# A change to a kernel

A Trainium2 kernel in raw Bass. Each change is traced through the code before it is run; then its result is given, and at the end why.

## The inputs

From the reference program:

~~~python
D_MODEL = 1024
BATCH = 1
SEQ = 256
DEPTH = 1
GLA_HEADS = 4
GLA_DK = 64
GLA_DV = 128
GLA_GATE_RANK = 16
GLA_GATE_TEMP = 16.0
GLA_CHUNK = 64
SWA_HEADS = 8
SWA_KV_HEADS = 2
SWA_HEAD_DIM = 64
SWA_WINDOW = 128
SWA_BLOCK = 128
PEER_HEADS = 8
PEER_N_KEYS = 128
PEER_N_EXPERTS = PEER_N_KEYS * PEER_N_KEYS
PEER_QUERY_DIM = 256
PEER_TOPK = 16
PEER_TOKEN_BLOCK = 128
RMS_EPS = 1e-6
GLA_QK_WIDTH = GLA_HEADS * GLA_DK
GLA_WIDTH = GLA_HEADS * GLA_DV
SWA_WIDTH = SWA_HEADS * SWA_HEAD_DIM
SWA_KV_WIDTH = SWA_KV_HEADS * SWA_HEAD_DIM
MIX_WIDTH = GLA_WIDTH + SWA_WIDTH
IN_WIDTH = 2 * GLA_QK_WIDTH + GLA_WIDTH + GLA_GATE_RANK + GLA_WIDTH + SWA_WIDTH + 2 * SWA_KV_WIDTH
DEPTH_2 = 2
N_HEADS = 8
HEAD_DIM = D_MODEL // N_HEADS
Q_LORA = 256
KV_LORA = 128
IDX_HEADS = 8
IDX_DIM = 64
IDX_TOPK_MAX = 256
N_KV_GROUPS = 2
HEADS_PER_GROUP = N_HEADS // N_KV_GROUPS
CMP_LEN = 32
CMP_STRIDE = 16
CMP_HID = 256
SLC_BLK = 64
N_SLC_MAX = 16
WIN = 512
D_FF = 4 * D_MODEL
Q_BLK = 128
def setup_inputs(seed=0):
    out = dict(first_inputs(seed))
    for name, value in second_inputs(seed + 1).items():
        if name != "x":
            out[name + "_2"] = value
    return out
def setup_inputs(seed=0):
    import zlib
    import numpy as np
    out = dict(_drawn_inputs(seed))
    spreads = {}
    factors = {'norm2_g': 3.291,
     'b_gla_alpha': 2.944,
     'gla_norm_g': 3.818,
     'swa_norm_g': 3.269,
     'g_attn_2': 2.708,
     'g_mlp_2': 15.709,
     'a_g_q_lat_2': 3.11,
     'a_g_kv_lat_2': 8.0,
     'a_g_k_idx_2': 3.164,
     'g_kv_shared_2': 200.0,
     'cmp_pos_k_2': 28.37,
     'g_final_2': 175.449,
     'cmp_pos_v_2': 64.0}
    for name, (base, spread) in spreads.items():
        noise = np.random.default_rng([zlib.crc32(name.encode()), seed]).standard_normal(out[name].shape)
        drawn = base * np.exp(spread * noise) if base else spread * noise
        out[name] = __import__('jax').numpy.asarray(drawn.astype(out[name].dtype))
    for name, factor in factors.items():
        out[name] = (out[name] * factor).astype(out[name].dtype)
    return out
~~~

## The kernel

This version passes the check below. Parts that the changes do not touch are left out, as marked.

~~~python
from contextlib import ExitStack
import concourse.bass as bass
from concourse import mybir
ALU = mybir.AluOpType
ACT = mybir.ActivationFunctionType
F32 = mybir.dt.float32
BF16 = mybir.dt.bfloat16
F32R = mybir.dt.float32r
U32 = mybir.dt.uint32
I32 = mybir.dt.int32
AX = mybir.AxisListType.X
P = 128
T = 256
TT = T // P
D = 1024
C = D // P
EPS = 1e-6
NEG = -1e30
RING = 4
# ... lines 20 to 24 left out
SH, SD = 8, 64
PH, NKEY, TOPK = 8, 128, 16
NH, HD = 8, 128
IH, IDIM, ITOP = 8, 64, 64
QL = 256
NB = 32
CL, CS, NCMP = 32, 16, 15
HID = 256
FF = 4096
# ... lines 34 to 37 left out
SLOT, _n = {}, 0
for _name, _k in _COUNTS:
    SLOT[_name] = _n
# ... lines 41 to 48 left out
USE, _n = {}, 0
for _name, _k in _USES:
    USE[_name] = _n
# ... lines 52 to 66 left out
BODY = 8
# ... lines 68 to 75 left out
NORMS = ["n1", "gla", "swa", "n2", "fin", "attn0", "lat", "mlp0", "attn1", "mlp1", "fin2"]
NORM = {n: i + 1 for i, n in enumerate(NORMS)}
SQUARED = {n: i + 1 for i, n in enumerate(n for n in NORMS if n not in ("mlp0", "attn1", "mlp1"))}
def attention_units():
    units = [("swa", tt, j + 4 * half, 0, True, True) for tt in range(TT) for j in range(4) for half in range(2)]
# ... lines 81 to 84 left out
SPAN = {k: (min(i for i, u in enumerate(UNITS) if u[0] == k), 1 + max(i for i, u in enumerate(UNITS) if u[0] == k))
# ... lines 86 to 89 left out
SEMS = """inputs_loaded consts_made casts_made c_silu ada_used chain_dve chain_act chain_pool slots_used evacs alr_psum
alr_copied z_psum squares sums roots normed la_parts ex_ready ex_done gla_ops kl_psum kl_copied gla_scores
gla_scores_masked state_psum states_ready intra_psum inter_psum intra_copied gla_o_ready gla_done att_scored
att_biased att_max att_exp att_normed att_transposed att_copied att_pv att_out peer_scored peer_copied
peer_read split_hi split_lo split_lo_pool x_hi x_split raw_hi raw_lo raw_sq sum_ready x_chunks slice_hi slice_lo act_hi gate_logits gates_exp lists_ready
lists_psum lists_copied ones_set onehots products combined weighted acc_copied turned acc_done x_ready widx_psum
# ... lines 96 to 103 stand in the diff
        def sb(name, shape, dt=F32, offset=None):
            size = {F32: 4, F32R: 4, BF16: 2}[dt]
            for k in shape[1:]:
                size *= k
            assert offset is not None or place["next"] + size <= nc.sbuf_usable_end
            if offset is None:
                offset = place["next"]
                place["next"] += -(-size // 64) * 64
            where[name] = offset
            return nc.alloc_sbuf_tensor_at(name, shape, dt, offset=offset)
        where = {}
        s = {n: ctx.enter_context(nc.semaphore(n)) for n in SEMS}
        slot_full = [ctx.enter_context(nc.semaphore(f"slot_full{k}")) for k in range(RING)]
        ada_full = [ctx.enter_context(nc.semaphore(f"ada_full{k}")) for k in range(ARING)]
        ring = sb("ring", [P, RING, D])
        ring_lo = sb("ring_lo", [P, RING, D], F32R, where["ring"])
        ring_hi = sb("ring_hi", [P, 2, D], F32R)
        big = sb("big", [P, NKEY, T])
        XT = sb("XT", [P, C, T])
        Xh, Xl = sb("Xh", [P, C, T], F32R), sb("Xl", [P, C, T], F32R)
        scr = sb("scr", [P, 2 * D])
        sq = sb("sq", [P, C, T])
# ... lines 126 to 128 left out
        ident = sb("ident", [P, P])
# ... lines 130 to 134 left out
        eps = sb("eps", [P, 1])
        stats = sb("stats", [P, 16])
        sinks = sb("sinks", [P, SH])
# ... lines 138 to 150 left out
            elif len(dims) == 4:
                v = v.rearrange("p (a b c d) -> p a b c d", b=dims[1], c=dims[2], d=dims[3])
            return v
        vh = sb("vh", [P, 2, T], F32R, where["sq"])
        vl = sb("vl", [P, 2, T], F32R, where["sq"] + 2 * T * 4)
        X2h, X2l = sb("X2h", [P, C, T], F32R, where["scr"]), sb("X2l", [P, C, T], F32R, where["tk"])
# ... lines 157 to 162 stand in the diff
            at["back"] += n
            return sb(name, [P, *dims], F32R, offset)[:, :, :]
        HTf = area("front", C, T)
        keysT = area("front", 2 * P)
        brow = area("front", NH, BROW)
        early = brow.rearrange("p a b -> p (a b)")
        Rg, Psw = early[:, 0:D], early[:, D:D + 4 * 288].rearrange("p (a b) -> p a b", b=288)
        aring = area("front", ARING, D)
        cs = area("front", D)
# ... lines 172 to 225 left out
        act_h, act_l = area_r("act_h", 4, T), area_r("act_l", 4, T)
        pacc = ctx.enter_context(nc.psum_tensor("pacc", [P, C, T], F32))
        paccf = pacc[:, :, :].rearrange("p a b -> p (a b)")
# ... lines 229 to 235 left out
        def column(name, i=0):
            return cols[:, COL[name] + i:COL[name] + i + 1]
# ... lines 238 to 257 left out
        def tick(g, per_round, base):
            return base if g is None else g * per_round + base
        halves = (slice(0, 512), slice(512, D))
        def split_high(act, name, k, g=None):
            n = SLOT[name] + k
            act.wait_ge(slot_full[n % RING], tick(g, BODY // RING * 16, 16 * (n // RING + 1)))
            act.wait_ge(s["slots_used"], tick(g, BODY, n - 1))
            for half in halves:
                nc.scalar.activation(ring_hi[:, n % 2, half], ring[:, n % RING, half], ACT.Copy).then_inc(s["split_hi"], 1)
        def split_low(eng, api, name, k, g=None):
            n = SLOT[name] + k
            for j, half in enumerate(halves):
                eng.wait_ge(s["split_hi"], tick(g, 2 * BODY, 2 * (SPLIT[name] + k) + j + 1))
                api.tensor_tensor(ring_lo[:, n % RING, half], ring[:, n % RING, half],
                                  ring_hi[:, n % 2, half], ALU.subtract).then_inc(s[LOW[name][0]], 1)
        block = ctx.enter_context(nc.Block())
        @block.sync
        def _(sp):
            for k in range(RING):
                sp.dma_start(ring[:, k, :], weights_d[k, :, :]).then_inc(slot_full[k], 16)
            with sp.Fori(1, NSLOT // RING) as g:
                for k in range(RING):
# ... lines 280 to 288 stand in the diff
            def step(ins):
                n[0] += 1
                ins.then_inc(s["chain_pool"], 1)
                pool.wait_ge(s["chain_pool"], n[0])
            for k in range(ARING):
                pool.dma_start(aring[:, k, :], ada_d[k, :, :]).then_inc(ada_full[k], 16)
            step(nc.gpsimd.memset(ident[:, :], 0.0))
            step(nc.gpsimd.memset(mask64, 1.0))
            step(nc.gpsimd.affine_select(out=ident[:, :], in_=ident[:, :], compare_op=ALU.not_equal, fill=1.0, base=0,
                                         pattern=[[-1, P]], channel_multiplier=1))
            for half in range(2):
                m = mask64[half * 64:half * 64 + 64, :]
# ... lines 301 to 317 left out
            pool.wait_ge(s["slots_used"], SLOT["peer_q"])
# ... lines 319 to 323 left out
            pool.wait_ge(s["x_ready"], 2)
# ... lines 325 to 328 left out
            pool.dma_start(small, small_d[:, :, 16:48]).then_inc(s["bias_loaded"], 16)
# ... lines 330 to 340 left out
            def add_squares(name):
                for c in range(1, C):
                    pool.wait_ge(s["raw_sq"], RAW[name] + c + 1)
                    last = nc.gpsimd.tensor_tensor(ssum, sq[:, 0, :] if c == 1 else ssum, sq[:, c, :], ALU.add)
# ... lines 345 to 348 left out
            for tt in range(TT):
                n_key = (tt + 1) * P
                pool.wait_ge(s["rel_added"], NH * (tt + 1))
                if tt:
                    pool.wait_ge(s["causal_done"], tt)
                nc.gpsimd.affine_select(out=score[:, tt, 0:n_key], in_=score[:, tt, 0:n_key], compare_op=ALU.is_ge,
                                        fill=NEG, base=tt * P, pattern=[[-1, n_key]],
# ... lines 356 to 361 stand in the diff
            def wait_slot(n):
                pe.wait_ge(slot_full[n % RING], 16 * (n // RING + 1))
            def project(n, e, rhs):
                wait_slot(n)
                if e >= 2:
                    pe.wait_ge(s["evacs"], e - 1)
# ... lines 368 to 370 left out
                last.then_inc(s["slots_used"], 1)
            def project_tokens(n, e, lhs):
                wait_slot(n)
                pe.wait_ge(s["evacs"], e - 1)
# ... lines 375 to 378 left out
                last.then_inc(s["slots_used"], 1)
            def norm_sum(k, chunks=C):
                pe.wait_ge(s["squares"], SQUARED[k])
                for c in range(chunks):
                    last = mm(pn[:, 0:T], ones[:, :], sq[:, c, :], start=(c == 0), stop=(c == chunks - 1))
                last.then_inc(s["sums"], 1)
            def split_ready(name, k, half, g):
                sem, before = LOW[name]
                pe.wait_ge(s[sem], tick(g, 2 * BODY, 2 * (before + k) + half + 1))
# ... lines 388 to 391 left out
            def up_slot(name, k, e, g, per_round, x=None, xs=(Xh, Xl)):
                n = SLOT[name] + k
                pe.wait_ge(s["evacs"], tick(g, per_round, e - 1))
                for c in range(C):
                    if c % 4 == 0:
                        split_ready(name, k, c // 4, g)
                        if x is not None:
                            pe.wait_ge(s["x_split"], 2 * XSPLIT[x] + c // 4 + 1)
                    last = three(entry(e), n, slice(c * P, (c + 1) * P), xs[0][:, c, :], xs[1][:, c, :], c == 0, c == C - 1)
                last.then_inc(s["slots_used"], 1)
            def raw_slot(name, between):
                n, (xh, xl) = SLOT[name], raw_x[name]
                pe.wait_ge(s["evacs"], USE[name] - 1)
# ... lines 405 to 410 left out
                last.then_inc(s["slots_used"], 1)
            def one_sum(name):
                pe.wait_ge(s["sum_ready"], ("mlp0", "mlp1").index(name) + 1)
# ... lines 414 to 419 left out
            def down_slot(name, k, xh, xl, g):
                n = SLOT[name] + k
                for m in range(C):
                    if m % 4 == 0:
                        split_ready(name, k, m // 4, g)
                    last = three(pacc[:, m, :], n, slice(m * P, (m + 1) * P), xh, xl, False, False)
                last.then_inc(s["slots_used"], 1)
            def token_slot(name, k, xh, xl, g):
                n = SLOT[name] + k
                for half, w in enumerate(halves):
                    split_ready(name, k, half, g)
                    for tt in range(TT):
                        out = paccf[:, tt * D + half * 512:tt * D + (half + 1) * 512]
                        rows = slice(tt * P, (tt + 1) * P)
                        mm(out, xh[:, rows], ring_hi[:, n % 2, w], start=False, stop=False, skip_group_check=True)
                        mm(out, xl[:, rows], ring_hi[:, n % 2, w], start=False, stop=False, skip_group_check=True)
                        last = mm(out, xh[:, rows], ring_lo[:, n % RING, w], start=False, stop=False, skip_group_check=True)
                last.then_inc(s["slots_used"], 1)
# ... lines 438 to 445 left out
            def attend(kind, query, keys, values, extra=None):
# ... lines 447 to 461 left out
                def products(u):
# ... lines 463 to 466 left out
                    rows, per_key = values(u)
# ... lines 468 to 491 left out
            pe.wait_ge(s["normed"], NORM["n1"])
# ... lines 493 to 509 left out
            for h in range(GH):
                for c in range(NCHUNK):
                    for i in range(NSUB):
                        rows = slice((c % 2) * 64, (c % 2) * 64 + 64)
# ... lines 514 to 525 left out
            for c in range(3):
                for h in range(GH):
                    rows = slice((c % 2) * 64, (c % 2) * 64 + 64)
# ... lines 529 to 533 left out
            for h in range(GH):
                for c in range(NCHUNK):
                    rows = slice((c % 2) * 64, (c % 2) * 64 + 64)
# ... lines 537 to 547 left out
            pe.wait_ge(s["squares"], SQUARED["gla"])
            pe.wait_ge(s["intra_copied"], 1)
            mm(pm[:, :], ones[:, :], sq[:, 0:2, :], start=True, stop=True)
            mm(pn[:, :], ones[:, :], sq[:, 2:4, :], start=True, stop=True).then_inc(s["sums"], 1)
            pe.wait_ge(s["roots"], NORM["gla"])
# ... lines 553 to 564 left out
            pe.wait_ge(s["normed"], NORM["swa"])
# ... lines 566 to 568 left out
            pe.wait_ge(s["normed"], NORM["n2"])
            def key_scores(i):
                pe.wait_ge(s["evacs"], USE["peer_q"] + i + 1)
# ... lines 572 to 592 left out
            with pe.Fori(GATED_FROM // BODY, (GATED_FROM + GROUPS) // BODY) as g:
                for k in range(BODY):
                    up_slot("peer_u", k, USE["peer_u"] + k, g, BODY)
                    pe.wait_ge(s["onehots"], tick(g, BODY, k - GATED_FROM + 1))
                    pe.wait_ge(s["combined"], tick(g, BODY, k - GATED_FROM + 1))
# ... lines 598 to 605 left out
            def open_acc():
                for b in range(2 * 4):
                    last = mm(paccf[:, b * T:(b + 1) * T], zeros[:, 0:P], zeros[:, :], start=(b % 2 == 0), stop=False,
                              skip_group_check=True)
                return last
            def close_acc():
                for b in range(2 * 4):
                    last = mm(paccf[:, b * T:(b + 1) * T], zeros[:, 0:P], zeros[:, :], start=False, stop=True,
                              skip_group_check=True)
                last.then_inc(s["acc_done"], 1)
# ... lines 616 to 626 left out
            pe.wait_ge(s["normed"], NORM["attn0"])
# ... lines 628 to 635 left out
            pe.wait_ge(s["squares"], SQUARED["lat"])
# ... lines 637 to 639 left out
            mm(pm[:, :], ones[:, :], sq[:, 2:4, :], start=True, stop=True).then_inc(s["sums"], 1)
            pe.wait_ge(s["normed"], NORM["lat"])
            for i in range(2):
# ... lines 643 to 648 left out
                last.then_inc(s["slots_used"], 1)
            n, e = SLOT["q_idx"], USE["q_idx"]
            wait_slot(n)
            pe.wait_ge(s["evacs"], e)
# ... lines 653 to 656 left out
            last.then_inc(s["slots_used"], 1)
# ... lines 658 to 663 left out
            for h in range(NH):
                last = mm(pacc[:, h, :], slot(n)[:, h * P:(h + 1) * P], qT[:, h, :], start=True, stop=True)
            last.then_inc(s["slots_used"], 1)
            pe.wait_ge(s["evacs"], e + 2)
            pe.wait_ge(s["ckv_copied"], 1)
            for i in range(TT * IH):
                tt, h = i // IH, i % IH
                rows = slice((h % 2) * 64, (h % 2) * 64 + 64)
                if i >= 4:
                    pe.wait_ge(s["rel_relu"], i - 3)
                mm(score_psum(i)[:, 0:(tt + 1) * P], qi[rows, h // 2, tt * P:(tt + 1) * P], ki[rows, 0:(tt + 1) * P],
# ... lines 675 to 677 left out
            attend("dsa", lambda u: qa[:, UNITS[u][2], UNITS[u][1] * P:(UNITS[u][1] + 1) * P],
                   lambda u: ckv[:, 0:keys_of(u)], lambda u: (slice(0, P), [ckvT[:, k, :] for k in range(TT)]))
            pe.wait_ge(s["att_out"], OUTNO[SPAN["dsa"][1] - 1] + 1)
            n = SLOT["uv"]
            wait_slot(n)
            for h in range(NH):
                last = mm(pacc[:, h, :], slot(n)[:, h * P:(h + 1) * P], oT[:, h, :], start=True, stop=True)
# ... lines 685 to 707 stand in the diff
            for i in range(1, 8):
                up_slot("kv", i, USE["kv"] + i, None, 0)
            pe.wait_ge(s["hs_ready"], C)
            for i in range(8, 12):
                project_tokens(SLOT["kv"] + i, USE["kv"] + i, HS)
            pe.wait_ge(s["windows_ready"], 1)
            for kv in range(2):
                for i in range(8):
                    n = SLOT[("w1k", "w1v")[kv]] + i
# ... lines 717 to 720 left out
                    last.then_inc(s["slots_used"], 1)
            pe.wait_ge(s["hid_gelu"], 2)
            for kv in range(2):
                for j in range(2):
                    last = nc.tensor.transpose(paccf[:, (2 * kv + j) * 32:(2 * kv + j) * 32 + 2 * NCMP],
                                               hgelu[0:2 * NCMP, kv, j * P:(j + 1) * P],
                                               ident[0:2 * NCMP, 0:2 * NCMP])
# ... lines 728 to 737 left out
            last.then_inc(s["slots_used"], 1)
# ... lines 739 to 746 left out
            pe.wait_ge(s["evacs"], USE["b_o"])
# ... lines 748 to 754 left out
            for tt in range(TT):
                last = nc.tensor.transpose(pm[:, tt * P:(tt + 1) * P],
                                           cP[:, tt * NH:(tt + 1) * NH, :], ident[:, :])
            last.then_inc(s["cmp_t"], 1)
            pe.wait_ge(s["cmp_t_copied"], 1)
            def nsa_keys(u):
                _, tt, h, b = UNITS[u][:4]
                return KV[:, (4, 8)[b] + h // 4, 0:keys_of(u)]
            def nsa_values(u):
                _, tt, h, b = UNITS[u][:4]
                return slice(0, P), [KV[:, (6, 10)[b] + h // 4, k * P:(k + 1) * P] for k in range(TT)]
            attend("nsa", lambda u: qT[:, UNITS[u][2], UNITS[u][1] * P:(UNITS[u][1] + 1) * P], nsa_keys, nsa_values,
                   lambda u: (vcz[:, UNITS[u][2], :], pcT[:, UNITS[u][1], :]))
            pe.wait_ge(s["att_out"], OUTNO[SPAN["nsa"][1] - 1] + 1)
# ... lines 769 to 775 stand in the diff
            def step(ins):
                n[0] += 1
                ins.then_inc(s["chain_act"], 1)
                act.wait_ge(s["chain_act"], n[0])
            def f(out, in_, func, **k):
                return nc.scalar.activation(out, in_, func, **k)
            def squares(src, dst):
                f(dst, src, ACT.Square).then_inc(s["squares"], 1)
            def root(k, width=D):
                act.wait_ge(s["sums"], k)
                f(R[:, 0:T], pn[:, 0:T], ACT.Sqrt, scale=1.0 / width, bias=eps[:, 0:1]).then_inc(s["roots"], 1)
            def raw_high(name, c):
                col, at0 = raw_gain[name]
                f(raw_x[name][0][:, c, :], XT[:, c, :], ACT.Copy, scale=column(col, at0 + c)).then_inc(s["raw_hi"], 1)
            def raw_square(name, c):
                f(sq[:, c, :], XT[:, c, :], ACT.Square).then_inc(s["raw_sq"], 1)
            def x_high(x, j):
                f(Xh[:, 4 * j:4 * j + 4, :], x, ACT.Copy).then_inc(s["x_hi"], 1)
# ... lines 794 to 796 left out
            def evac(n_slot, dst, src, **k):
                act.wait_ge(s["slots_used"], n_slot + 1)
                f(dst, src, k.pop("func", ACT.Copy), **k).then_inc(s["evacs"], 1)
            def attend(kind, out_of):
                u0, u1 = SPAN[kind]
                Sx, Px, PTx = (Ssw, Psw, PTsw) if kind == "swa" else (Sb, Pb, PTb)
                def exps(u):
# ... lines 804 to 807 left out
                    f(Px[:, u % 4, 0:wid], Sx[:, u % 4, 0:wid], ACT.Exp, bias=stats[:, u % 4:u % 4 + 1],
                      accum_out=stats[:, 4 + u % 4:5 + u % 4]).then_inc(s["att_exp"], 1)
# ... lines 810 to 815 left out
                def outs(u):
                    if UNITS[u][5]:
                        rows, dst = out_of(u)
# ... lines 819 to 851 left out
            f(zln, zab, ACT.Ln, bias=ones[:, 0:1]).then_inc(s["la_parts"], 1)
# ... lines 853 to 876 left out
            f(kp, kp, ACT.Exp, scale=inv).then_inc(s["ex_done"], 1)
            act.wait_ge(s["kl_psum"], 1)
            f(klT, paccf[:, 512:1024].rearrange("p (a b c) -> p a b c", a=HP, b=TT), ACT.Copy).then_inc(s["kl_copied"], 1)
# ... lines 880 to 886 left out
            act.wait_ge(s["sums"], NORM["gla"])
            act.wait_ge(s["row_stored"], 16)
            f(Rg[:, 0:512], pm[:, :], ACT.Sqrt, scale=1.0 / GV, bias=eps[:, 0:1])
            f(Rg[:, 512:1024], pn[:, :], ACT.Sqrt, scale=1.0 / GV, bias=eps[:, 0:1]).then_inc(s["roots"], 1)
# ... lines 891 to 901 left out
            act.wait_ge(s["normed"], NORM["swa"])
# ... lines 903 to 906 left out
            act.wait_ge(s["x_ready"], 1)
# ... lines 908 to 910 left out
            act.wait_ge(s["normed"], NORM["n2"])
# ... lines 912 to 929 left out
            def expert_tile(k, g=None):
                act.wait_ge(s["slots_used"], tick(g, BODY, SLOT["peer_u"] + k + 1))
                dst = big[:, k, :] if g is None else big[:, bass.ds(g * BODY + k, 1), :]
                f(dst, entry(USE["peer_u"] + k), ACT.Gelu).then_inc(s["evacs"], 1)
            def gated_tile(k, place, g=None):
                act.wait_ge(s["slots_used"], tick(g, BODY, SLOT["peer_u"] + k + 1))
                act.wait_ge(s["weighted"], tick(g, BODY, k - GATED_FROM + 1))
                f(place, entry(USE["peer_u"] + k), ACT.Gelu).then_inc(s["evacs"], 1)
# ... lines 938 to 974 left out
            act.wait_ge(s["acc_done"], 1)
            f(scr[:, 0:D], paccf[:, 0:D], ACT.Copy).then_inc(s["acc_copied"], 1)
            act.wait_ge(s["x_ready"], 2)
            squares(XT[:, :, :], sq[:, :, :])
            root(NORM["fin"])
            act.wait_ge(s["x_ready"], 3)
# ... lines 981 to 984 left out
            act.wait_ge(s["evacs"], USE["a_in"] + 4)
# ... lines 986 to 989 left out
            f(wi, pm[:, 0:TT * IH].rearrange("p (a b) -> p a b", a=TT), ACT.Copy,
              scale=float(IH) ** -0.5 * float(IDIM) ** -0.5).then_inc(s["widx_copied"], 1)
            act.wait_ge(s["sums"], NORM["lat"])
            f(R[:, 0:T], pn[:, 0:T], ACT.Sqrt, scale=1.0 / QL, bias=eps[:, 0:1])
            f(R[:, T:3 * T], pm[:, :], ACT.Sqrt, scale=1.0 / P, bias=eps[:, 0:1]).then_inc(s["roots"], 1)
            for i in range(2):
                act.wait_ge(s["slots_used"], SLOT["uq"] + i + 1)
                last = f(qT[:, 4 * i:4 * i + 4, :], pacc[:, 4 * i:4 * i + 4, :], ACT.Copy)
            last.then_inc(s["q_copied"], 1)
            act.wait_ge(s["slots_used"], SLOT["q_idx"] + 1)
            for j in range(2):
                f(qi[:, 2 * j:2 * j + 2, :], pu[:, (USE["q_idx"] + j) % 2, :].rearrange("p (a b) -> p a b", a=2), ACT.Copy)\
                    .then_inc(s["evacs"], 1)
            act.wait_ge(s["ckv_psum"], 1)
            f(ckvT, pn[:, 0:T].rearrange("p (a b) -> p a b", a=TT), ACT.Copy).then_inc(s["ckv_copied"], 1)
            act.wait_ge(s["slots_used"], SLOT["uk"] + 1)
            f(qa, pacc[:, :, :], ACT.Copy, scale=float(HD) ** -0.5).then_inc(s["qabs_copied"], 1)
# ... lines 1007 to 1014 left out
            act.wait_ge(s["slots_used"], SLOT["uv"] + 1)
            both_high(pacc)
            split_high(act, "a_o", 1)
            def after_product(product, name):
                for i in range(C):
                    act.wait_ge(s["evacs"], USE[product] + i + 1)
# ... lines 1021 to 1026 left out
            def mlp(name, x_no, tiles):
                root(NORM[name])
                def hidden_tile(k, g=None):
                    j, done = k % 4, (k // BODY) * 4 + k % 4
                    act.wait_ge(s["evacs"], tick(g, 4, USE[name] + done + 1))
                    f(act_t[:, j, :], relu_t[:, j, :], ACT.Square)
                    f(act_h[:, j, :], relu_t[:, j, :], ACT.Square).then_inc(s["act_hi"], 1)
# ... lines 1034 to 1054 left out
            act.wait_ge(s["slots_used"], SLOT["kv"] + 8)
            act.wait_ge(s["normed"], NORM["attn1"])
            both_high(HTb)
            for kv in range(2):
                act.wait_ge(s["slots_used"], SLOT[("w1k", "w1v")[kv]] + 8)
                f(hgelu[0:2 * NCMP, kv, :], (pm, pn)[kv][0:2 * NCMP, 0:HID], ACT.Gelu_apprx_tanh).then_inc(s["hid_gelu"], 1)
            act.wait_ge(s["hid_psum"], 1)
            f(hid.rearrange("p a b c -> p (a b) c"),
              paccf[:, 0:P].rearrange("p (a c) -> p a c", c=32)[:, :, 0:2 * NCMP], ACT.Copy).then_inc(s["hid_copied"], 1)
            act.wait_ge(s["slots_used"], SLOT["w2"] + 1)
# ... lines 1065 to 1067 left out
            for i in range(C):
                if i + 2 < C:
                    split_high(act, "b_in", i + 2)
                evac(SLOT["b_in"] + i, qT[:, i, :], entry(USE["b_in"] + i), scale=float(HD) ** -0.5)
            act.wait_ge(s["gate_psum"], 1)
            f(gates, pm[:, 0:TT * 24].rearrange("p (a b) -> p a b", a=TT), ACT.Exp, scale=-1.0).then_inc(s["gate_exp"], 1)
            act.wait_ge(s["cmp_shifted"], 1)
            f(cP, cS, ACT.Exp).then_inc(s["cmp_exp"], 1)
            act.wait_ge(s["cmp_t"], 1)
            f(pcT, pm[:, 0:T].rearrange("p (a b) -> p a b", a=TT), ACT.Copy).then_inc(s["cmp_t_copied"], 1)
            split_high(act, "b_o", 0)
            split_high(act, "b_o", 1)
            attend("nsa", lambda u: (slice(0, P), oT[:, UNITS[u][2], UNITS[u][1] * P:(UNITS[u][1] + 1) * P]))
            act.wait_ge(s["att_out"], OUTNO[SPAN["nsa"][1] - 1] + 1)
# ... lines 1082 to 1090 stand in the diff
            n = [0]
            def step(ins):
                n[0] += 1
                ins.then_inc(s["chain_dve"], 1)
                dve.wait_ge(s["chain_dve"], n[0])
            def x_low(name, x, j):
                dve.wait_ge(s["x_hi"], 2 * XSPLIT[name] + j + 1)
                v.tensor_tensor(Xl[:, 4 * j:4 * j + 4, :], x, Xh[:, 4 * j:4 * j + 4, :], ALU.subtract)\
# ... lines 1099 to 1102 left out
            def scaled(dst, src, gains, k, width=T):
                dve.wait_ge(s["roots"], k)
                step(v.reciprocal(R[:, 0:T], R[:, 0:T]))
                for c in range(len(gains)):
                    last = v.scalar_tensor_tensor(dst[:, c, :], src[:, c, :], gains[c], R[:, 0:T], ALU.mult, ALU.mult)
                return last
            def attend(kind, bias, gate=None, filler=None):
# ... lines 1110 to 1145 left out
            def modulation(first, count):
                for n in range(first, first + count):
                    dve.wait_ge(ada_full[n % ARING], 16 * (n // ARING + 1))
                    v.tensor_tensor_reduce(out=aring[:, n % ARING, :], in0=aring[:, n % ARING, :], in1=cs, scale=1.0, scalar=0.0,
                                           op0=ALU.mult, op1=ALU.add, accum_out=mod[:, n:n + 1]).then_inc(s["ada_used"], 1)
# ... lines 1151 to 1182 left out
            dve.wait_ge(s["evacs"], 18)
# ... lines 1184 to 1219 left out
            dve.wait_ge(s["roots"], NORM["gla"])
# ... lines 1221 to 1225 left out
            dve.wait_ge(s["normed"], NORM["gla"])
            v.tensor_tensor(og, og, rs, ALU.mult).then_inc(s["gla_done"], 1)
# ... lines 1228 to 1242 left out
            v.tensor_copy(stats[:, 0:1], stats[:, 0:1]).then_inc(s["normed"], 1)
            x_low("w_out", os_, 1)
            def raw_low(name, c):
                col, at0 = raw_gain[name]
                dve.wait_ge(s["raw_hi"], RAW[name] + c + 1)
                v.scalar_tensor_tensor(raw_x[name][1][:, c, :], XT[:, c, :], column(col, at0 + c), raw_x[name][0][:, c, :],
                                       ALU.mult, ALU.subtract).then_inc(s["raw_lo"], 1)
            def raw_residual(product, name):
                for i in range(C):
                    e = USE[product] + i
                    dve.wait_ge(s["slots_used"], SLOT[product] + i + 1)
                    v.tensor_tensor(XT[:, i, :], entry(e), XT[:, i, :], ALU.add).then_inc(s["evacs"], 1)
# ... lines 1255 to 1262 left out
            def inverse_root(k):
                dve.wait_ge(s["roots"], k)
                v.reciprocal(R[:, 0:T], R[:, 0:T]).then_inc(s["chain_dve"], 1)
                n[0] += 1
                dve.wait_ge(s["chain_dve"], n[0])
            def residual(name, gate=None):
                for i in range(C):
# ... lines 1270 to 1272 left out
                    dve.wait_ge(s["slots_used"], SLOT[name] + i + 1)
                    if gate is None:
                        v.tensor_tensor(XT[:, i, :], entry(e), XT[:, i, :], ALU.add).then_inc(s["evacs"], 1)
                    else:
                        v.scalar_tensor_tensor(XT[:, i, :], entry(e), gate(i), XT[:, i, :], ALU.mult, ALU.add)\
                            .then_inc(s["evacs"], 1)
                dve.wait_ge(s["evacs"], USE[name] + C)
                v.tensor_copy(stats[:, 0:1], stats[:, 0:1]).then_inc(s["x_ready"], 1)
# ... lines 1281 to 1306 left out
            for i in range(2 * PH):
                h, half = i // 2, i % 2
# ... lines 1309 to 1325 left out
            for q in range(2):
                for tt in range(TT):
                    for h in range(0, PH, 4):
# ... lines 1329 to 1333 left out
                        k0 = 512 + tt * 256 + q * 128 + h * 16
# ... lines 1335 to 1345 left out
            v.tensor_tensor(lists[:, 2, :, :].rearrange("p a (h k) -> p (a h) k", k=16), g3,
                            strided(mx[:, 0:1], [[1, 16], [0, 16]]), ALU.mult).then_inc(s["lists_ready"], 1)
# ... lines 1348 to 1360 left out
            def combine(j, g=None):
                dve.wait_ge(s["products"], tick(g, BODY, j + 1 - (GATED_FROM if g is not None else 0)))
                w = big[:, :, j * 4:j * 4 + 4] if g is None else big[:, :, bass.ds(g * 4 * BODY + (4 * j - 4 * GATED_FROM), 4)]
                dve.wait_ge(s["weighted"], tick(g, BODY, j + 2 - (GATED_FROM if g is not None else 0)))
                v.tensor_tensor(w, (pm, pn)[j % 2][:, :].rearrange("p (t e) -> p e t", t=4), w, ALU.mult)\
                    .then_inc(s["combined"], 1)
            def weigh(k, place, g=None):
                dve.wait_ge(s["evacs"], tick(g, BODY, USE["peer_u"] + k + 1))
                w = big[:, k, :] if g is None else big[:, bass.ds(g * BODY + k, 1), :].rearrange("p a b -> p (a b)")
                v.tensor_tensor(w, place, w, ALU.mult).then_inc(s["weighted"], 1)
            def slice_low(k, g=None):
                dve.wait_ge(s["slice_hi"], tick(g, BODY, k + 1))
                src = big[:, k, :] if g is None else big[:, bass.ds(g * BODY + k, 1), :].rearrange("p a b -> p (a b)")
                v.tensor_tensor(vl[:, k % 2, :], src, vh[:, k % 2, :], ALU.subtract).then_inc(s["slice_lo"], 1)
            v.tensor_copy(stats[:, 0:1], stats[:, 0:1]).then_inc(s["combined"], 2)
            v.tensor_copy(stats[:, 1:2], stats[:, 1:2]).then_inc(s["weighted"], 2)
# ... lines 1377 to 1381 left out
            with dve.Fori(GATED_FROM // BODY, (GATED_FROM + GROUPS) // BODY - 1) as g:
                for k in range(BODY):
                    combine(k, g)
                    first_keys(k + 2, g)
                    dve.wait_ge(s["combined"], tick(g, BODY, k - GATED_FROM + 3))
# ... lines 1387 to 1409 left out
            dve.wait_ge(s["acc_done"], 1)
            v.tensor_copy(scr[:, D:2 * D], paccf[:, D:2 * D]).then_inc(s["acc_copied"], 1)
# ... lines 1412 to 1415 left out
            last.then_inc(s["x_ready"], 1)
            dve.wait_ge(s["x_ready"], 2)
            scaled(XT, XT, [column("fin", c) for c in range(C)], NORM["fin"]).then_inc(s["x_ready"], 1)
            dve.wait_ge(s["x_ready"], 3)
            v.tensor_copy(stats[:, 0:1], stats[:, 0:1]).then_inc(s["normed"], 1)
            scaled(HTb, XT, [column("attn", c) for c in range(C)], NORM["attn0"]).then_inc(s["normed"], 1)
            dve.wait_ge(s["roots"], NORM["lat"])
# ... lines 1423 to 1429 left out
            for i in range(TT * IH):
# ... lines 1431 to 1433 left out
                if i % IH:
                    dve.wait_ge(s["rel_added"], i)
                    v.scalar_tensor_tensor(score[:, tt, 0:L], rel[:, i % 4, 0:L], wi[:, tt, h:h + 1], score[:, tt, 0:L],
                                           ALU.mult, ALU.add).then_inc(s["rel_added"], 1)
# ... lines 1438 to 1457 left out
            def dsa_bias(u, S, ps):
# ... lines 1459 to 1461 left out
                v.tensor_tensor(S, S, selb[:, tt, 0:L], ALU.add).then_inc(s["att_biased"], 1)
# ... lines 1463 to 1467 left out
            def mlp_out(name, k):
                inverse_root(NORM[name])
                v.tensor_copy(stats[:, 0:1], stats[:, 0:1]).then_inc(s["normed"], 1)
                def relu(k, g=None):
                    j, done = k % 4, (k // BODY) * 4 + k % 4
                    dve.wait_ge(s["slots_used"], tick(g, BODY, SLOT[name] + k + 1))
                    v.scalar_tensor_tensor(relu_t[:, j, :], entry(USE[name] + j), 0.0, R[:, 0:T], ALU.max, ALU.mult)\
                        .then_inc(s["evacs"], 1)
                def hidden_low(k, g=None):
                    done = (k // BODY) * 4 + k % 4 + (0 if name == "mlp0" else FF // P)
                    dve.wait_ge(s["act_hi"], tick(g, 4, done + 1))
                    v.tensor_tensor(act_l[:, k % 4, :], act_t[:, k % 4, :], act_h[:, k % 4, :], ALU.subtract)\
                        .then_inc(s["act_tiles"], 1)
# ... lines 1481 to 1497 left out
            dve.wait_ge(s["acc_done"], 2)
            for c in range(C):
                v.tensor_tensor(XT[:, c, :], pacc[:, c, :], XT[:, c, :], ALU.add).then_inc(s["x_chunks"], 1)
# ... lines 1501 to 1505 left out
            def kv_out(i):
                dve.wait_ge(s["slots_used"], SLOT["kv"] + i + 1)
                if i < 8:
                    v.tensor_tensor(KV[:, KV_TILES[i], :], entry(USE["kv"] + i), R[:, 0:T], ALU.mult).then_inc(s["evacs"], 1)
                else:
                    v.tensor_copy(KV[:, KV_TILES[i], :], entry(USE["kv"] + i)).then_inc(s["evacs"], 1)
# ... lines 1512 to 1522 left out
            dve.wait_ge(s["evacs"], USE["kv"] + 4)
# ... lines 1524 to 1539 left out
            dve.wait_ge(s["slots_used"], SLOT["w2"] + 1)
# ... lines 1541 to 1563 left out
            step(v.tensor_tensor(cP4[:, :, :, 0:NCMP], cP4[:, :, :, 0:NCMP], on_blocks(cmask), ALU.mult))
            step(v.tensor_reduce(cst[:, 1, :], cP, AX, ALU.add))
            step(v.tensor_scalar(cst[:, 1, :], cst[:, 1, :], 1e-30, None, ALU.max))
            step(v.reciprocal(cst[:, 2, :], cst[:, 1, :]))
            g0 = strided(gates[:, 0, 0:1], [[3, TT * NH]])
            step(v.tensor_tensor(cst[:, 3, :], cst[:, 2, :], g0, ALU.mult))
            v.tensor_tensor(cP, cP, strided(cst[:, 3, 0:1], [[1, TT * NH], [0, 16]]), ALU.mult)\
                .then_inc(s["cmp_ready"], 1)
            def nsa_bias(u, S, ps):
                L = keys_of(u)
                v.tensor_tensor(S, ps, Bt[:, UNITS[u][2], T - L:T], ALU.add).then_inc(s["att_biased"], 1)
            split_low(dve, v, "b_o", 0)
            split_low(dve, v, "b_o", 1)
            attend("nsa", nsa_bias, lambda u: gates[:, UNITS[u][1], 3 * UNITS[u][2] + 1 + UNITS[u][3]:
                                                    3 * UNITS[u][2] + 2 + UNITS[u][3]])
# ... lines 1579 to 1588 stand in the diff
    from concourse.bass_utils import run_bass_kernel_spmd
    a = {k: np.asarray(v) for k, v in inputs.items()}
    def tiles(w):
        return w.reshape(C, P, -1, P).transpose(2, 1, 0, 3).reshape(-1, P, D)
    w_in = a["w_in"][0]
    cut = np.cumsum([256, 256, 512, 16, 512, 512, 128, 128])
    qg, kg, vg, alr, rg, qs, ks, vs = np.split(w_in, cut[:-1], axis=1)
    pair = np.array([[j, j + 4] for j in range(4)]).ravel()
    qs = qs.reshape(D, SH, SD)[:, pair].reshape(D, -1)
    w_out = a["w_out"][0]
    w_out = np.concatenate([w_out[:512], w_out[512:].reshape(SH, SD, D)[pair].reshape(512, D)])
    swa_g = a["swa_norm_g"][0].reshape(SH, SD)[pair].reshape(-1)
    u = a["peer_u"][0].reshape(NKEY, NKEY, C, P).transpose(1, 3, 2, 0).reshape(NKEY, P, D)
    v = a["peer_v"][0].reshape(NKEY, NKEY, D).transpose(1, 0, 2)
# ... lines 1603 to 1605 left out
    def rows2(w):
        return w.reshape(2, P, -1, 512).transpose(2, 1, 0, 3).reshape(-1, P, D)
    def mlp(l):
        up = tiles(a["w_up_2"][l]).reshape(-1, 4, P, D)
        down = a["w_down_2"][l].reshape(-1, 4, P, D)
# ... lines 1611 to 1616 left out
    weights = np.concatenate([
# ... lines 1618 to 1621 left out
        w1(a["cmp_w1_k_2"]), w1(a["cmp_w1_v_2"]), w2, tiles(b_in[:, :D]), tiles(a["b_w_o_2"][0]), mlp(1)])
    assert weights.shape == (NSLOT, P, D)
    small = np.concatenate([alr, a_in[:, 448:456], b_in[:, D:]], axis=1).reshape(C, P, 48).transpose(1, 0, 2)
    def cols(x):
        return x.reshape(-1, P).T
    k_idx_g = a["a_g_k_idx_2"][0]
    columns = np.concatenate([
        cols(a["b_ada"][0]), cols(a["norm1_g"][0]), cols(a["norm2_g"][0]), cols(a["b_gla_alpha"][0]),
        cols(a["gla_norm_g"][0]), cols(swa_g), cols(a["final_g"]), cols(a["g_attn_2"].reshape(-1)),
        cols(a["g_mlp_2"].reshape(-1)), cols(a["a_g_q_lat_2"][0]), cols(a["a_g_kv_lat_2"][0]),
        cols(np.concatenate([k_idx_g, k_idx_g])), cols(a["g_kv_shared_2"]), cols(a["g_final_2"]),
# ... lines 1633 to 1635 left out
    ratio = np.log(np.maximum(dist, 1).astype(np.float32) / np.float32(exact)) / np.float32(np.log(4096 / exact))
    large = exact + (ratio * np.float32(NB - exact)).astype(np.int32)
    bucket = np.where(dist < exact, dist, np.minimum(large, NB - 1))
    onehot = (bucket[None, :] == np.arange(NB)[:, None]).astype(np.float32)
    arrays = {
        "xT": a["x"][0].reshape(T, C, P).transpose(2, 1, 0),
# ... lines 1642 to 1648 stand in the diff
    args = [nc.dram_tensor(k, x.shape, mybir.dt.from_np(x.dtype), kind="ExternalInput").ap() for k, x in arrays.items()]
# ... lines 1650 to 1653 stand in the diff
~~~

## The check

Each version is built for the chip and then run in the instruction-level simulator with its race detector on. The run must end, and the outputs must be finite and agree with the reference within bounds. A version can fail by a data race, a semaphore race, a deadlock, NaN or inf, wrong values, a read of memory that it has not written, or a refusal by the build. The simulator fills memory that was never written with NaN and refuses most reads of bytes that still belong to an earlier tile.

## Change 1, to the kernel above

~~~diff
--- before.py
+++ after.py
@@ -96,8 +96,8 @@
 widx_copied rel_psum rel_relu rel_added causal_done relb_spread row_psum row_copied row_stored bias_loaded
 bias_ready q_copied qabs_copied ckv_psum ckv_copied act_tiles hs_ready windows_ready hid_gelu hid_psum
 hid_copied hid_spread kc_copied vc_ready gate_psum gate_exp cmp_psum cmp_shifted cmp_exp cmp_ready cmp_t
-cmp_t_copied out_ready out_stored""".split()
-def build(nc, xT_d, c_d, cols_d, ada_d, weights_d, small_d, alpha_d, keys_d, relb_d, onehot_d, sinks_d, out_d):
+cmp_t_copied weights_row_loaded rows_done row_squares row_roots out_ready out_stored""".split()
+def build(nc, xT_d, c_d, cols_d, ada_d, weights_d, small_d, alpha_d, keys_d, relb_d, onehot_d, sinks_d, fin_row_d, out_d):
     ctx = ExitStack()
     with ctx:
         place = {"next": -(-nc.sbuf_base // 64) * 64}
@@ -157,6 +157,9 @@
         raw_x = {"mlp0": (X2h, X2l), "kv": (Xh, Xl), "mlp1": (X2h, X2l)}
         raw_gain = {"mlp0": ("mlp", 0), "kv": ("kv_sh", 0), "mlp1": ("mlp", C)}
         ssum = R[:, T:2 * T]
+        fin_row = sb("fin_row", [P, D], F32, where["Xh"])
+        scratch = sb("scratch", [P, TT, D], F32, where["Xl"])
+        out_rows = sb("out_rows", [P, TT, D], F32, where["sq"])
         def area_r(name, *dims):
             n = dims[0] * dims[1]
             offset = where["big"] + 4 * at["back"]
@@ -280,9 +283,11 @@
                     sp.wait_ge(s["slots_used"], g * RING + (k + 1 - RING))
                     sp.dma_start(ring[:, k, :], weights_d[bass.ds(g * RING + k, 1), :, :].rearrange("a p n -> (a p) n"))\
                         .then_inc(slot_full[k], 16)
-            sp.wait_ge(s["out_ready"], 1)
-            sp.dma_start(out_d, sq[:, :, :].rearrange("p a b -> p (a b)")).then_inc(s["out_stored"], 16)
-            sp.wait_ge(s["out_stored"], 16)
+            for i in range(2 * TT):
+                sp.wait_ge(s["out_ready"], i + 1)
+                sp.dma_start(out_d[:, i * 512:(i + 1) * 512], out_rows[:, i // 2, i % 2 * 512:(i % 2 + 1) * 512])\
+                    .then_inc(s["out_stored"], 16)
+            sp.wait_ge(s["out_stored"], 16 * 2 * TT)
         @block.gpsimd
         def _(pool):
             n = [0]
@@ -356,6 +361,8 @@
                                         channel_multiplier=1).then_inc(s["causal_done"], 1)
             add_squares("mlp0")
             add_squares("mlp1")
+            pool.wait_ge(s["slots_used"], SLOT["mlp1"])
+            pool.dma_start(fin_row[:, :], fin_row_d.partition_broadcast(P)).then_inc(s["weights_row_loaded"], 16)
         @block.tensor
         def _(pe):
             mm = nc.tensor.matmul
@@ -685,23 +692,58 @@
             last.then_inc(s["slots_used"], 1)
             for i in range(C):
                 up_slot("a_o", i, USE["a_o"] + i, None, 0, "a_o" if i == 0 else None)
+            def down(name, k, g):
+                done = 0 if name == "mlp0" else FF // P
+                pe.wait_ge(s["act_tiles"], tick(g, 4, done + k // BODY * 4 + k % 4 + 1))
+                if name == "mlp0":
+                    down_slot(name, k, act_h[:, k % 4, :], act_l[:, k % 4, :], g)
+                else:
+                    token_slot(name, k, act_h[:, k % 4, :], act_l[:, k % 4, :], g)
+            def residual_rows(product):
+                for c in range(C):
+                    pe.wait_ge(s["evacs"], USE[product] + c + 1)
+                    for tt in range(TT):
+                        at0 = tt * D + c * P
+                        mm(paccf[:, at0:at0 + P], XT[:, c, tt * P:(tt + 1) * P], ident[:, :], start=(c % 4 == 0), stop=False,
+                           skip_group_check=True)
+            def last_rows(name, k):
+                n = SLOT[name] + k
+                for tt in range(TT):
+                    rows = slice(tt * P, (tt + 1) * P)
+                    xh, xl = act_h[:, k % 4, rows], act_l[:, k % 4, rows]
+                    for half, w in enumerate(halves):
+                        out = paccf[:, tt * D + half * 512:tt * D + (half + 1) * 512]
+                        split_ready(name, k, half, None)
+                        mm(out, xh, ring_hi[:, n % 2, w], start=False, stop=False, skip_group_check=True)
+                        mm(out, xl, ring_hi[:, n % 2, w], start=False, stop=False, skip_group_check=True)
+                        last = mm(out, xh, ring_lo[:, n % RING, w], start=False, stop=True, skip_group_check=True)
+                    last.then_inc(s["rows_done"], 1)
             def mlp(name):
-                open_acc()
-                done = 0 if name == "mlp0" else FF // P
-                def four_down(g):
-                    for k in range(4):
-                        pe.wait_ge(s["act_tiles"], tick(g, 4, done + k + 1))
-                        down_slot(name, 4 + k, act_h[:, k, :], act_l[:, k, :], g)
+                if name == "mlp0":
+                    open_acc()
                 raw_slot(name, lambda c: None)
                 one_sum(name)
                 for k in range(1, 4):
                     up_slot(name, k, USE[name] + k, None, 4, None, raw_x[name])
-                four_down(None)
-                with pe.Fori(1, FF // P // 4) as g:
+                if name == "mlp1":
+                    residual_rows("b_o")
+                for k in range(4, 8):
+                    down(name, k, None)
+                with pe.Fori(1, FF // P // 4 - (name == "mlp1")) as g:
                     for k in range(4):
                         up_slot(name, k, USE[name] + k, g, 4, None, raw_x[name])
-                    four_down(g)
-                close_acc()
+                    for k in range(4, 8):
+                        down(name, k, g)
+                if name == "mlp0":
+                    close_acc()
+                else:
+                    k0 = 2 * FF // P - BODY
+                    for k in range(k0, k0 + 4):
+                        up_slot(name, k, USE[name] + k // BODY * 4 + k % 4, None, 4, None, raw_x[name])
+                    for k in range(k0 + 4, k0 + 7):
+                        down(name, k, None)
+                    pe.wait_ge(s["act_tiles"], 2 * FF // P)
+                    last_rows(name, k0 + 7)
             mlp("mlp0")
             raw_slot("kv", lambda c: sum_chunk("kv", c - 1, False) if c else None)
             sum_chunk("kv", C - 1, True)
@@ -769,7 +811,6 @@
             for i in range(C):
                 up_slot("b_o", i, USE["b_o"] + i, None, 0, "b_o" if i == 0 else None)
             mlp("mlp1")
-            norm_sum("fin2")
         @block.scalar
         def _(act):
             n = [0]
@@ -1082,9 +1123,14 @@
             both_high(oT)
             after_product("b_o", "mlp1")
             mlp("mlp1", 6, 32)
-            act.wait_ge(s["x_ready"], 4)
-            squares(XT[:, :, :], sq[:, :, :])
-            root(NORM["fin2"])
+            act.wait_ge(s["roots"], NORM["mlp1"])
+            for tt in range(TT):
+                act.wait_ge(s["rows_done"], tt + 1)
+                f(scratch[:, tt, :], paccf[:, tt * D:(tt + 1) * D], ACT.Square,
+                  accum_out=stats[:, tt:tt + 1]).then_inc(s["row_squares"], 1)
+                act.wait_ge(s["row_squares"], tt + 1)
+                f(stats[:, 4 + tt:5 + tt], stats[:, tt:tt + 1], ACT.Sqrt, scale=1.0 / D, bias=eps[:, 0:1])\
+                    .then_inc(s["row_roots"], 1)
         @block.vector
         def _(dve):
             v = nc.vector
@@ -1579,10 +1625,16 @@
             both_low("b_o", oT)
             raw_residual("b_o", "mlp1")
             mlp_out("mlp1", 3)
-            dve.wait_ge(s["acc_done"], 3)
-            v.tensor_tensor(XT[:, :, :], pacc[:, :, :], XT[:, :, :], ALU.add).then_inc(s["x_ready"], 1)
-            dve.wait_ge(s["x_ready"], 4)
-            scaled(sq, XT, [column("fin2", c) for c in range(C)], NORM["fin2"]).then_inc(s["out_ready"], 1)
+            def rows_out(tt):
+                dve.wait_ge(s["row_roots"], tt + 1)
+                step(v.reciprocal(stats[:, 8 + tt:9 + tt], stats[:, 4 + tt:5 + tt]))
+                for half in halves:
+                    v.scalar_tensor_tensor(out_rows[:, tt, half], paccf[:, tt * D + half.start:tt * D + half.stop],
+                                           stats[:, 8 + tt:9 + tt], fin_row[:, half], ALU.mult, ALU.mult)\
+                        .then_inc(s["out_ready"], 1)
+            dve.wait_ge(s["weights_row_loaded"], 16)
+            rows_out(0)
+            rows_out(1)
 def kernel(**inputs):
     import numpy as np
     import concourse.bacc as bacc
@@ -1642,7 +1694,7 @@
         "c": a["c"][0], "cols": columns, "ada": a["w_ada"][0].T.reshape(MOD, P, D),
         "weights": weights, "small": small, "w_alpha": a["w_gla_alpha"][0],
         "keys": np.concatenate([a["peer_keys_1"][0].T, a["peer_keys_2"][0].T], axis=1),
-        "rel_bias": a["rel_bias_2"], "bucket_onehot": onehot, "sinks": a["swa_sinks"][0],
+        "rel_bias": a["rel_bias_2"], "bucket_onehot": onehot, "sinks": a["swa_sinks"][0], "fin_row": a["g_final_2"],
     }
     arrays = {"in_" + k: np.ascontiguousarray(x) for k, x in arrays.items()}
     nc = bacc.Bacc("TRN2", target_bir_lowering=False, num_devices=1)
@@ -1650,4 +1702,4 @@
     args.append(nc.dram_tensor("outT", (P, C * T), F32, kind="ExternalOutput").ap())
     build(nc, *args)
     r = run_bass_kernel_spmd(nc, [arrays], core_ids=[0])
-    return r.results[0]["outT"].reshape(P, C, T).transpose(2, 1, 0).reshape(1, T, D)
+    return r.results[0]["outT"].reshape(P, TT, D).transpose(1, 0, 2).reshape(1, T, D)
~~~

### Trace

1. Hunks in order.
- SEMS gains `weights_row_loaded`, `rows_done`, `row_squares`, `row_roots`; `build` gains `fin_row_d`.
- New aliases: `fin_row` on Xh, `scratch` on Xl, `out_rows` on sq.
- SP stores four pieces of 512 columns. Pool loads `fin_row`.
- PE: new `down`, `residual_rows`, `last_rows`; mlp1 builds token rows in `paccf`, with its last round peeled. `norm_sum("fin2")` goes.
- ACT: row squares and roots through `stats`. DVE: `rows_out`.
- Host: `fin_row` input, and a new reshape of the output.

2. Arguments. The array order ends "sinks", "fin_row", then the output is appended; `build` ends `sinks_d, fin_row_d, out_d`. These agree. The host uses `g_final_2` whole, as it uses `final_g` whole in `columns`. A [D] vector broadcast over P gives [P, 1024], the shape of `fin_row`. The rank of `g_final_2` is not printed.

3. Alias sizes. Xh, Xl and sq each take 8*256*4 = 8192 bytes per partition. `fin_row` takes 4096, `scratch` 2*1024*4 = 8192, `out_rows` 8192. All fit, with no growth of the space.

4. Can the `fin_row` DMA overwrite a live Xh? Pool waits `slots_used >= SLOT["mlp1"]`. The weights are concatenated with b_o directly before mlp(1), so every b_o matmul has finished by then. The first b_o slot waited for both halves of `x_split`, so DVE's reads of Xh in `x_low` are finished too. `raw_x["mlp1"]` is (X2h, X2l), which lie on scr and tk. Nothing printed uses Xh afterwards. The same chain covers `scratch` on Xl, written only after `rows_done`. Whether `relu_t` or `act_t` share those bytes is in left-out lines.

5. sq under `out_rows`. sq was read by Pool in `add_squares("mlp1")`; the sum goes to `one_sum` on PE through `sum_ready`, then `root(NORM["mlp1"])` on ACT, then `inverse_root` on DVE. DVE writes `out_rows` far later, so the reads are ordered first.

6. mlp0 after the rewrite. `four_down` waited `done + k + 1` for k 0..3 and used slot 4+k. `down` with k = 4..7 waits `done + 0 + k%4 + 1` = 1..4 and uses slot k. The Fori keeps limit 8. `open_acc` and `close_acc` remain. Unchanged.

7. `residual_rows` in PSUM banks. at0 = tt*1024 + c*128. For tt=0, c=0..3 fills bank 0 and c=4..7 bank 1; tt=1 fills banks 2 and 3. `start` is true at c=0 and c=4, once per bank and token tile. At c=1 the bits of columns 128..255 are clear, so start=False overwrites. No second start clears bank 0 later. That matches the zero-region rule of the Trainium skill's PSUM page. The product is XT chunk transposed times identity: out[token, channel], both operands F32 in SBUF.

8. Is the XT chunk final? `raw_residual("b_o", ...)` adds into XT with an `evacs` increment per chunk, and PE waits `USE["b_o"] + c + 1`. The removed final add was the only later write printed. Old users of pacc: PE waited for the last nsa `att_out` before b_o, and the old `open_acc` wrote these banks even earlier. No new conflict there.

9. First down trip in mlp1: k=4, act_tiles >= 32+0+0+1 = 33. `token_slot` uses act_h columns as stationary [128 hidden, 128 tokens] and a ring row [128 hidden, 512 channels]. Down weights are stored `reshape(-1, 4, P, D)`, hidden on partitions, so this is the right product. It accumulates onto set bits.

10. Loop and peel. 4096/128/4 = 8, so the Fori runs g = 1..6. A middle trip g=3, k=5 waits 12+32+1+1 = 46, which is right. Peel: k0 = 64-8 = 56. Up k=56..59 has e = USE+28+0..3, so the wait e-1 equals what g=7 would give; `entry` parity is unchanged, since 28 is even. `split_ready` gives 2*(before+56)+half+1, equal to tick(7, 16, ...). Down k=60..62 waits 32+28+1..3 = 61..63; then 64 and `last_rows(63)` with act_h[3]. Slot residues mod 4 and mod 2 survive adding 56.

11. `last_rows` never increments `slots_used`. Who needs the last count? SP's final reload waits at most NSLOT-RING. `split_high` of the last slot waits n-1 = NSLOT-2. Printed waits never ask for NSLOT. The up tiles of round 7 still increment for ACT and DVE. No deadlock is found.

12. Stop flags: each of four banks gets stop=True on its third product of the last slot. `rows_done` rises to 1 after banks 0,1 and to 2 after banks 2,3, on a matmul; matmuls complete in order by the Trainium skill's TensorE page.

13. Bank conflicts at the tail. ACT squares banks 0,1 while PE may write banks 2,3: disjoint. DVE reads banks 0,1 after `row_roots` 1, while ACT squares banks 2,3: disjoint. DVE reads 2,3 after `row_roots` 2, after ACT's square. No shared bank.

14. `stats`. ACT writes column 0 by accum, and DVE copied stats[:, 0:1] at the start of `mlp_out`. Is that ordered? DVE's relus follow it on a FIFO engine; ACT waits on their `evacs`, and `rows_done` depends on all of them. ACT waits `row_squares` tt+1 before Sqrt reads column tt. DVE waits `row_roots`, writes 8+tt under `step`, then uses it. Columns 0,1 / 4,5 / 8,9 are separate. Whether a left-out DVE line touches stats later is not visible.

15. ACT's `roots >= 10`: mlp1 is tenth in NORMS and `inverse_root` already needs that value, so it is met. Removing x_ready 4, acc_done 3 and sums 11 leaves no printed waiter on them.

16. `rows_out` operands: in0 in PSUM, scalar and in1 in SBUF, output SBUF F32. One PSUM tensor input, legal. `weights_row_loaded` 16 is one DMA.

17. Output. i=3 waits out_ready 4, stores out_rows[:, 1, 512:1024] to columns 1536..2047; total wait is 64 = 4*16. The host reshape (P, TT, D) transposed gives token tt*128+p. The mathematics is row / sqrt(mean + eps) * gain, as before.

18. Weighing. Nothing printed fails. The riskiest access is the `fin_row` DMA onto Xh during mlp1, closed by `pool.wait_ge(s["slots_used"], SLOT["mlp1"])` and by `raw_x["mlp1"]` being X2h/X2l. Residual doubt lies in unseen aliases and stats uses. The forecast is a pass.

Verdict before the run: it passes the check (chance of passing: 83 in 100).

### Result

The version passed the check. It also gave the right result on a Trainium2 chip.

## Why change 1 passed

A near version deadlocked:

~~~text
DeadlockException: Deadlock detected!
simulate(): machine quiescent with 12 timeline(s) still parked — deadlock:
  Core 0: ACT waits for PE, PE waits for DVE, DVE waits for ACT.
  The program has branches, so an instruction said to be still to come may never run.
  Core 0: ACT is stuck at I-7563 (Activation, kernel.py:269): slots_used (Sem108) is 484 and must be >= 485. PE I-5565 (Matmult, kernel.py:443) would add 1, but comes 12 instructions after I-5552, where PE is stuck; 2 more instructions would add to it.
[cut]
~~~

From that version to this one:

~~~diff
--- before.py
+++ after.py
@@ -741,7 +741,7 @@
                     for k in range(k0, k0 + 4):
                         up_slot(name, k, USE[name] + k // BODY * 4 + k % 4, None, 4, None, raw_x[name])
-                    pe.wait_ge(s["act_tiles"], 2 * FF // P)
                     for k in range(k0 + 4, k0 + 7):
                         down(name, k, None)
+                    pe.wait_ge(s["act_tiles"], 2 * FF // P)
                     last_rows(name, k0 + 7)
             mlp("mlp0")
~~~

The easiest place to break is the peeled last round on PE. ACT splits each ring slot into the two-deep `ring_hi` behind `act.wait_ge(s["slots_used"], tick(g, BODY, n - 1))`, and ACT also makes the hidden tiles behind `act_tiles`. DVE, which adds to `act_tiles`, waits for ACT's splits too, so PE must free down slots before it asks for the last tile. The passing version does so: `down` for k = 60, 61, 62 waits `act_tiles` 61, 62, 63, and only then stands `pe.wait_ge(s["act_tiles"], 2 * FF // P)`, which is 64. These are the values that the old `four_down` waited for in its last round.

The near version put the wait for 64 before those three slots. Its message shows `slots_used` at 484, with ACT needing 485. Three increments remained, matching the three `down` slots, since `last_rows` adds none. So slot k = 60 is likely the one that would give 485, and ACT was likely splitting k = 62 (its n - 1 is 485). ACT waited for PE, DVE for ACT's split, and PE for DVE's `act_tiles`. The exact ACT order is in left-out lines. The rule comes from the code and the message: a wait must not ask for a tile whose producer is queued behind slots that the waiter frees later. The chip run passed as well.

The trace in hindsight. Step 10 decided it: the peel waits 61..63 and then 64, recounted correctly, with the three slots first. Step 11 closed the deadlock question through the final `slots_used` count alone. It did not follow the cycle from ACT's split wait to `act_tiles`, so the order that the near version breaks was recorded but never tested. Step 18 named the `fin_row` load as riskiest; the runs show nothing against its closing lines. Steps 2, 4 and 14 left open the rank of `g_final_2`, aliases of Xh and Xl, and unseen uses of `stats`; the pass shows no fault there for this program.

To carry over. When a pipelined round is peeled and a wait is moved or merged, check that its producer can reach the awaited value using only the slots already freed before that wait, following the in-order queue of each engine in the loop.
